# A change to a kernel

A Trainium2 kernel in Tile for eight cores. Each change is traced through the code before it is run; then its result is given, and at the end why.

## The reference

~~~python
import jax, jax.numpy as jnp
from jax import lax
import numpy as np
D_MODEL = 2048
BATCH = 1
SEQ = 256
DEPTH = 1
N_MIXERS = 2
N_A_LAYERS = (DEPTH + N_MIXERS - 1) // N_MIXERS
N_B_LAYERS = DEPTH // N_MIXERS
HGRN_EXPAND = 128
HGRN_HEADS = D_MODEL // HGRN_EXPAND
HGRN_KEY_DIM = HGRN_HEADS * HGRN_EXPAND
HGRN_HEAD_V = D_MODEL // HGRN_HEADS
CHUNK = 64
CONV_WIDTH = 3
FFN_DIM = 5632
EPS = 1e-6
kernel_name = "bidir_hgrn2_shortconv_convffn_hybrid"
def rmsnorm(x, w):
    x32 = x.astype(jnp.float32)
    y = x32 * lax.rsqrt(jnp.mean(x32 * x32, axis=-1, keepdims=True) + EPS)
    return (y * w.astype(jnp.float32)).astype(x.dtype)
def dwconv3(z, w):
    L = z.shape[1]
    zp = jnp.pad(z, ((0, 0), (1, 1), (0, 0)))
    return w[0] * zp[:, :L] + w[1] * zp[:, 1:L + 1] + w[2] * zp[:, 2:]
def chunked_gated_recurrence(q, k, log_f, v):
    N, H, L, K = q.shape
    V = v.shape[-1]
    n_chunks = L // CHUNK
    def to_chunks(t):
        return t.reshape(N, H, n_chunks, CHUNK, t.shape[-1]).transpose(2, 0, 1, 3, 4)
    causal_in_chunk = jnp.tril(jnp.ones((CHUNK, CHUNK), dtype=bool))[:, :, None]
    def step(S, inp):
        qi, ki, gi, vi = inp
        b = jnp.cumsum(gi, axis=2)
        inter = jnp.einsum('nhtk,nhkv->nhtv', qi * jnp.exp(b), S)
        diff = b[:, :, :, None, :] - b[:, :, None, :, :]
        decay = jnp.exp(jnp.where(causal_in_chunk, diff, -jnp.inf))
        scores = jnp.einsum('nhtk,nhsk,nhtsk->nhts', qi, ki, decay)
        intra = jnp.einsum('nhts,nhsv->nhtv', scores, vi)
        b_last = b[:, :, -1]
        k_dec = ki * jnp.exp(b_last[:, :, None, :] - b)
        S_new = jnp.exp(b_last)[..., None] * S + jnp.einsum('nhck,nhcv->nhkv', k_dec, vi)
        return S_new, inter + intra
    S0 = jnp.zeros((N, H, K, V), jnp.float32)
    _, o = lax.scan(step, S0, (to_chunks(q), to_chunks(k), to_chunks(log_f), to_chunks(v)))
    return o.transpose(1, 2, 0, 3, 4).reshape(N, H, L, V)
def hgrn2_mixer(h, w_in, w_out, g_norm_w, lb_fwd, lb_bwd):
    B_, L, _ = h.shape
    K, D = HGRN_KEY_DIM, D_MODEL
    u = h @ w_in
    q, f_f, f_b, v, g = jnp.split(u, [K, 2 * K, 3 * K, 3 * K + D], axis=-1)
    q = jax.nn.silu(q)
    def gates(f_raw, lb):
        f = lb + (1.0 - lb) * jax.nn.sigmoid(f_raw.astype(jnp.float32))
        return 1.0 - f, jnp.log(f)
    k_f, lf_f = gates(f_f, lb_fwd)
    k_b, lf_b = gates(f_b, lb_bwd)
    def heads(t, d):
        return t.reshape(t.shape[0], L, HGRN_HEADS, d).transpose(0, 2, 1, 3).astype(jnp.float32)
    rev = lambda t: t[:, ::-1]
    qs = heads(jnp.concatenate([q, rev(q)], axis=0), HGRN_EXPAND)
    ks = heads(jnp.concatenate([k_f, rev(k_b)], axis=0), HGRN_EXPAND)
    ls = heads(jnp.concatenate([lf_f, rev(lf_b)], axis=0), HGRN_EXPAND)
    vs = heads(jnp.concatenate([v, rev(v)], axis=0), HGRN_HEAD_V)
    o = chunked_gated_recurrence(qs, ks, ls, vs)
    o = o[:B_] + o[B_:, :, ::-1]
    o = o.transpose(0, 2, 1, 3)
    gh = g.reshape(B_, L, HGRN_HEADS, HGRN_HEAD_V)
    o = rmsnorm(o, g_norm_w) * jax.nn.silu(gh.astype(jnp.float32))
    return o.reshape(B_, L, D).astype(h.dtype) @ w_out
def short_conv_mixer(h, w_in, w_conv, w_out):
    u = h @ w_in
    gate_b, gate_c, x_in = jnp.split(u, 3, axis=-1)
    z = dwconv3(gate_c * x_in, w_conv)
    return (gate_b * z) @ w_out
def conv_ffn(h, w_in, w_conv, w_out):
    up = dwconv3(h @ w_in, w_conv)
    gate, val = jnp.split(up, 2, axis=-1)
    return (jax.nn.silu(gate) * val) @ w_out
def setup_float32(seed: int = 0) -> dict:
    key = jax.random.key(0)
    ks = jax.random.split(key, 16)
    D, K, F = D_MODEL, HGRN_KEY_DIM, FFN_DIM
    nrm = lambda k, shape, scale: jax.random.normal(k, shape, jnp.float32) * scale
    return {
        "x": nrm(ks[0], (BATCH, SEQ, D), 1.0),
        "hgrn_w_in": nrm(ks[1], (N_A_LAYERS, D, 3 * K + 2 * D), D ** -0.5),
        "hgrn_w_out": nrm(ks[2], (N_A_LAYERS, D, D), D ** -0.5),
        "hgrn_gnorm": 1.0 + nrm(ks[3], (N_A_LAYERS, HGRN_HEAD_V), 0.02),
        "hgrn_lower_bounds": nrm(ks[4], (2, N_A_LAYERS, K), 1.0),
        "sconv_w_in": nrm(ks[5], (N_B_LAYERS, D, 3 * D), D ** -0.5),
        "sconv_w_conv": nrm(ks[6], (N_B_LAYERS, CONV_WIDTH, D), CONV_WIDTH ** -0.5),
        "sconv_w_out": nrm(ks[7], (N_B_LAYERS, D, D), D ** -0.5),
        "ffn_w_in": nrm(ks[8], (DEPTH, D, 2 * F), D ** -0.5),
        "ffn_w_conv": nrm(ks[9], (DEPTH, CONV_WIDTH, 2 * F), CONV_WIDTH ** -0.5),
        "ffn_w_out": nrm(ks[10], (DEPTH, F, D), F ** -0.5),
        "norm_pre_mix": 1.0 + nrm(ks[11], (DEPTH, D), 0.02),
        "norm_post_mix": 1.0 + nrm(ks[12], (DEPTH, D), 0.02),
        "norm_pre_ffn": 1.0 + nrm(ks[13], (DEPTH, D), 0.02),
        "norm_post_ffn": 1.0 + nrm(ks[14], (DEPTH, D), 0.02),
    }
def reference_float32(x, hgrn_w_in, hgrn_w_out, hgrn_gnorm, hgrn_lower_bounds,
              sconv_w_in, sconv_w_conv, sconv_w_out,
              ffn_w_in, ffn_w_conv, ffn_w_out,
              norm_pre_mix, norm_post_mix, norm_pre_ffn, norm_post_ffn):
    lb = jnp.cumsum(jax.nn.softmax(hgrn_lower_bounds.astype(jnp.float32), axis=1), axis=1)
    lb = lb - lb[:, :1]
    for i in range(DEPTH):
        j = i // N_MIXERS
        h = rmsnorm(x, norm_pre_mix[i])
        if i % N_MIXERS == 0:
            m = hgrn2_mixer(h, hgrn_w_in[j], hgrn_w_out[j], hgrn_gnorm[j], lb[0, j], lb[1, j])
        else:
            m = short_conv_mixer(h, sconv_w_in[j], sconv_w_conv[j], sconv_w_out[j])
        x = x + rmsnorm(m, norm_post_mix[i])
        h = rmsnorm(x, norm_pre_ffn[i])
        x = x + rmsnorm(conv_ffn(h, ffn_w_in[i], ffn_w_conv[i], ffn_w_out[i]), norm_post_ffn[i])
    return x
_drawn_inputs = setup_float32
def setup_float32(seed=0):
    import zlib
    import numpy as np
    out = dict(_drawn_inputs(seed))
    spreads = {}
    factors = {'hgrn_gnorm': 3.392, 'norm_post_mix': 3.532, 'norm_pre_ffn': 3.352, 'norm_post_ffn': 4.829}
    for name, (base, spread) in spreads.items():
        noise = np.random.default_rng([zlib.crc32(name.encode()), seed]).standard_normal(out[name].shape)
        drawn = base * np.exp(spread * noise) if base else spread * noise
        out[name] = __import__('jax').numpy.asarray(drawn.astype(out[name].dtype))
    for name, factor in factors.items():
        out[name] = (out[name] * factor).astype(out[name].dtype)
    return out
def setup_inputs():
    return {k: jnp.asarray(v).astype(jnp.bfloat16) for k, v in setup_float32(0).items()}
def reference(**inputs):
    out = reference_float32(**{k: v.astype(jnp.float32) for k, v in inputs.items()})
    return jax.tree.map(lambda v: v.astype(jnp.bfloat16), out)
~~~

## The kernel

This version passes the check below. Parts that the changes do not touch are left out, as marked.

~~~python
import contextlib
import dataclasses
import ml_dtypes
import numpy as np
import concourse.bass as bass
import concourse.tile as tile
from concourse import mybir
BF = mybir.dt.bfloat16
F32 = mybir.dt.float32
AF = mybir.ActivationFunctionType
ALU = mybir.AluOpType
AX = mybir.AxisListType
GROUPS = [list(range(8))]
D = 2048
SEQ = 256
FFN = 5632
FL = FFN // 8
EPS = 1e-6
BIG = 1e19
HALVES = ((0, 129), (129, 127))
NJ = (65, 127)
JS = (2, 1)
LEVELS = ((0, 0), (1, 1), (2, 2), (3, 3), (5, 4), (6, 5), (7, 6))
NWARM = 7
HOLDS = ((), (17,), (21,), (19,))
def input_shard_spec():
    cores = ("core_a", "core_b", "hbm")
    return {
        "hgrn_w_out": (None, None, cores),
        "ffn_w_out": (None, None, cores),
        "norm_post_mix": (None, cores),
        "norm_post_ffn": (None, cores),
    }
# ... lines 34 to 36 left out
    def fill(slot, h, parity):
        for col in range(128):
            blk = col // h
            lo, hi = blk * h, blk * h + h
            odd = (blk % 2) if parity is None else parity
            out[(t >= lo) & (t <= col) if odd else (t > col) & (t < hi), slot, col] = 1.0
# ... lines 43 to 65 left out
def _parity_table():
    p = np.zeros((8, 128, 2), np.float32)
    for r in range(8):
        p[r, :, 0] = r % 2
        p[r, :, 1] = 1 - r % 2
    return p
def kernel(tc: tile.TileContext, ins: dict, outs: list) -> None:
# ... lines 73 to 84 left out
    mult, add = ALU.mult, ALU.add
    sync_edge = mybir.DependencyInfo(mybir.DependencyClass.Sync, mybir.DependencyReason.DATA)
    with (
        tc.tile_pool(name="const", bufs=1) as cst,
        tc.tile_pool(name="keep", bufs=1) as kp,
        tc.psum_pool(name="banks", bufs=1) as pp,
    ):
        turns = {}
        def bank(b, shape, dt, name):
            if not isinstance(b, int):
                turns[b] = turns.get(b, -1) + 1
                b = b[turns[b] % len(b)]
            return pp.tile(shape, dt, name=name, tag=f"bank{b}")
        ET = mybir.EngineType
        TR, DB, ZB, XB = (6, 7), (4, 5, 1), (3, 0, 4, 5, 1, 2), (6, 7, 4, 3, 5)
        ident = cst.tile([128, 128], BF, name="ident")
        rowsA = cst.tile([16, 128], BF, name="rowsA")
        rowsN = cst.tile([16, 128], BF, name="rowsN")
        rowsB = cst.tile([5, 128], BF, name="rowsB")
        rowsC = cst.tile([6, FL], BF, name="rowsC")
        segt = cst.tile([128, 2, 9, 128], BF, name="segt")
        mskt = cst.tile([128, 5 * 32 + 256], BF, name="mskt")
        nwb = cst.tile([128, 256], BF, name="nwb")
        par = cst.tile([128, 2], F32, name="par")
        epst = cst.tile([128, 1], F32, name="epst")
        dmask = cst.tile([128, 128], F32, name="dmask")
        mean1 = cst.tile([128, 1], BF, name="mean1")
        mean2 = cst.tile([128, 1], BF, name="mean2")
        onesb = cst.tile([128, 128], BF, name="onesb")
        onesf = cst.tile([128, 128], F32, name="onesf")
        zero = cst.tile([128, 512], BF, name="zero")
        colsA = cst.tile([128, 16], F32, name="colsA")
        colsN = cst.tile([128, 16], F32, name="colsN")
        colsB = cst.tile([128, 5], F32, name="colsB")
        w12 = cst.tile([128, 2], F32, name="w12")
        cols2 = cst.tile([128, 7, 6], F32, name="cols2")
        colsm = cst.tile([128, 3], F32, name="colsm")
        xT = kp.tile([128, 16, SEQ], BF, name="xT")
        xoT = kp.tile([128, 2, SEQ], BF, name="xoT")
        wO1 = kp.tile([128, 16, 256], BF, name="wO1")
        wFA = kp.tile([128, 16, 2, 384], BF, name="wFA")
        wFB = kp.tile([128, 16, 2, 320], BF, name="wFB")
        wFm = kp.tile([128, 16, 2, 64], BF, name="wFm")
        wG = kp.tile([128, 8, 5, 256], BF, name="wG")
        wG2 = kp.tile([128, 4, 256], BF, name="wG2")
        malls = [kp.tile([128, 2, 8, (T + 1) // 2 * 2], BF, name=f"mall{hf}") for hf, (_, T) in enumerate(HALVES)]
        stalls = [kp.tile([128, 8, 8], F32, name=f"stall{hf}") for hf in range(2)]
        stalla = kp.tile([128, 8, 2], F32, name="stalla")
        msta = kp.tile([128, 2], F32, name="msta")
        msts = [kp.tile([128, 2, 4], F32, name=f"mst{hf}") for hf in range(2)]
        mms = [kp.tile([128, 2, (T + 1) // 2 * 2], BF, name=f"mm{hf}") for hf, (_, T) in enumerate(HALVES)]
        sps = [kp.tile([128, 2, 4, T], BF, name=f"sp{hf}") for hf, (_, T) in enumerate(HALVES)]
        YS = (((0, 130), (128, 128)), ((0, 66), (66, 64), (128, 128)))
        yall = [[kp.tile([128, 8, n], BF, name=f"yall{hd}{i}") for i, (_, n) in enumerate(YS[hd])] for hd in range(2)]
        def rsqrt(dst, src, scale=1.0):
            return nc.scalar.activation(dst, src, AF.Abs_reciprocal_sqrt, scale=scale, bias=epst[0 : src.shape[0], :])
        def table(name):
            tc.keep_in_program_order(nc.scalar.preload_act_table_set(name))
        RSQRT = "abs_reciprocal_sqrt_and_small"
        xv = x2d.rearrange("(g p) d -> p g d", p=128)
        wv = w_in.rearrange("(c p) (s n) -> p c s n", p=128, s=5)
        def stat_mm(pst, hf, ct, ks, first):
            t0, T = HALVES[hf]
            nj = NJ[hf]
            for j in range(JS[hf]):
                lo = 0 if j == 0 else T - nj
                for k in ks:
                    nc.tensor.matmul(pst[0:nj, j, k : k + 1], sps[hf][:, ct, k, lo : lo + nj], (mean2 if k == 1 else mean1)[:], start=first and j == 0 and k == ks[0], stop=ct == 1, skip_group_check=True)
        def ffw(c, j):
            if j < 10:
                w, k = (wFA, j % 5) if j % 5 < 3 else (wFB, j % 5 - 3)
                return w[:, c, j // 5, k * 128 : k * 128 + 128]
            return wFm[:, c].rearrange("p s n -> p (s n)")
        def pair(jj):
            return (jj, jj + 5) if jj < 5 else (10,)
        T0 = HALVES[0][1]
        PARTS = ((0, 66), (66, T0 - 66))
        TA = T0
        pbs, bs = [], [kp.tile([128, TA], F32, name="b0")]
        def input_term(k, cs):
            for c in cs:
                if c == 0:
                    pbs.append(bank(4, [128, 136], F32, f"pb{k}"))
                nc.tensor.matmul(pbs[k][:, 0:TA], ffw(c, pair(k)[1]), xT[:, c, 0:TA], start=c == 0, stop=c == 15, skip_group_check=True)
        with tc.tile_pool(name="stage1", bufs=1) as s1:
            E = [[s1.tile([128, 3, n, 256], BF, name=f"E{i}{p}") for p, n in enumerate((4, 5))] for i in range(2)]
            wA = s1.tile([128, 16, 2, 256], BF, name="wA")
            wB = s1.tile([128, 16, 256], BF, name="wB")
            wC = s1.tile([128, 16, 2, 256], BF, name="wC")
            wCf = wC[:].rearrange("p c s n -> p (c s n)").rearrange("p (a g n) -> p a g n", a=2, g=2)
            xr = [wCf[:, 0, g, :] for g in range(2)]
            def load_x(eng, lo, n):
                eng.dma_start(wCf[:, 0, :, lo * 256 : (lo + n) * 256], xv[:, :, lo * 256 : (lo + n) * 256])
            def load_w(dst, s, i):
                nc.sync.dma_start(dst, wv[:, 4 * i : 4 * i + 4, s, bass.ds(pid * 256, 256)])
# ... lines 180 to 198 left out
            def hold(i, ins):
                tc.add_manual_dep(wfd[i].ins, ins.ins.name, sync_edge, reason="exchange first")
# ... lines 201 to 216 left out
            def pick(ap, h, odd):
                return ap.rearrange("p d (b two h) -> p d b two h", two=2, h=h)[:, :, :, odd, :]
# ... lines 219 to 228 left out
            xw0 = s1.tile([128, 16, SEQ], BF, name="xw0")
            ssqh = cst.tile([128, 2, 2], F32, name="ssqh")
            ssq0 = cst.tile([128, 2], F32, name="ssq0")
            r0 = cst.tile([128, 2], F32, name="r0")
            nr0 = cst.tile([128, 2], F32, name="nr0")
            wAf = wA[:].rearrange("p c s n -> p (c s n)")
            wBf = wB[:].rearrange("p c n -> p (c n)")
            L = wAf[:, 0:1024].rearrange("p (g n) -> p g n", g=2)
# ... lines 237 to 240 left out
            S = [s1.tile([128, 3, 256], BF, name=f"S{i}") for i in range(2)]
            dgr = s1.tile([128, 2, 128], BF, name="dgr")
            r0b = s1.tile([128, 256], F32, name="r0b")
            kd = s1.tile([128, 2, 256], BF, name="kd")
            AT = wBf[:, 1024:2048].rearrange("p (a b c) -> p a b c", a=2, b=2)
            spread = [s1.tile([128, 2, 4, 32], BF, name=f"spread{i}") for i in range(2)]
            comp = s1.tile([128, 2, 2, 32], BF, name="comp")
            sq = [s1.tile([128, 256], BF, name=f"sq{i}") for i in range(2)]
            rs = [scr[:, 2048 + 256 * i : 2304 + 256 * i] for i in range(2)]
            yt = [scr[:, 256 * i : 256 * i + 256] for i in range(2)]
            ysb = [s1.tile([128, SEQ], BF, name=f"ysb{i}") for i in range(2)]
            with tc.tile_pool(name="tmp", bufs=2) as tp:
# ... lines 253 to 256 left out
                def gates(cs):
                    for c in cs:
                        for g in range(2):
                            nc.tensor.matmul(pf[g][:], xw0[:, c, g * 128 : g * 128 + 128], wA[:, c].rearrange("p s n -> p (s n)"), start=c == 0, stop=c == 15)
                region = contextlib.ExitStack()
                region.enter_context(tc.manual_schedule(engines={ET.PE, ET.Activation, ET.DVE}))
                if True:
                    pts = []
                    def turn(k):
                        pt = bank(XB, [128, 2, 256], BF, "pt")
                        pts.append(pt)
                        for cc in range(2):
                            for g in range(2):
                                c = 2 * k + cc
                                nc.tensor.transpose(pt[:, cc, g * 128 : g * 128 + 128], xr[g][:, c * 128 : c * 128 + 128], ident[:])
                    def scaled_x(dst, cols, k):
                        for cc in range(2):
                            c = 2 * k + cc
                            nc.vector.tensor_scalar(dst[:, c, :], pts[k][:, cc, :], cols[:, c : c + 1], None, mult)
                    def columns(dst, rows, n):
                        p = bank(0, [128, 16], BF, "pr")
                        nc.tensor.transpose(p[:, 0:n], rows[:], ident[0:n, 0:n])
                        nc.vector.tensor_copy(dst[:], p[:, 0:n])
# ... lines 280 to 326 left out
                for i in range(16, len(wfd)):
                    tc.add_manual_dep(wfd[i].ins, wfd[i - (4 if i < 23 else 6 if i < 32 else 3)].ins.name, sync_edge, reason="short queue")
                es = {}
                def proj(dst, w, lo, hi):
                    for i in range(lo, hi):
                        c, hd = i // 2, i % 2
                        nc.tensor.matmul(dst[:, hd, :], w(c)[:, hd * 128 : hd * 128 + 128], xw0[:, c, :], start=i == 0, stop=c == 15, skip_group_check=True)
# ... lines 334 to 347 left out
                def scaled_v():
                    for hd, g, pv in vs_ready:
                        nc.scalar.mul(vs[:, g, hd * 128 : hd * 128 + 128], pv[:, g, :], r0[:, g : g + 1])
                    vs_ready.clear()
                left = [128]
                def fill(n, it=[]):
                    n = max(0, min(n, left[0]))
                    left[0] -= n
                    if not it:
                        it.append(work())
                    while n > 0:
                        n -= next(it[0])
                def scaled(i, ps):
                    zz, e = (scr[:, k : k + 512].rearrange("p (h n) -> p h n", h=2) for k in (512 * i, 2048 + 512 * i))
                    nc.vector.tensor_mul(zz, ps[:], r0b[:].unsqueeze(1).to_broadcast([128, 2, 256]))
                    return zz, e
                def silu_q():
                    zz, e = es["q"] = scaled(0, pq)
                    nc.scalar.activation(e, zz, AF.Exp, scale=-1.0)
                    nc.vector.tensor_scalar(e, e, BIG, 1.0, ALU.min, add)
                def Ev(hd, slot):
                    return E[hd][slot > 3][:, :, slot - 4 * (slot > 3), :]
                def decay(hd, i):
                    part, d, g = i // 4, i // 2 % 2, i % 2
                    lo, n = (4 + g, 4) if part else (1, 3)
                    pd = bank(DB, [128, 4, 128], F32, "pd")
                    nc.tensor.matmul(pd[:, 0:n], L[:, g, d * 256 + hd * 128 : d * 256 + hd * 128 + 128], segt[:, d, lo : lo + n, :], start=True, stop=True)
                    nc.scalar.activation(E[hd][part][:, 2 - 2 * d, lo - 4 * part : lo - 4 * part + n, g * 128 : g * 128 + 128], pd[:, 0:n], AF.Exp, scale=-1.0)
                def keys(hd):
                    pk = bank(TR, [128, 2, 256], BF, "pk")
                    for d in range(2):
                        for g in range(2):
                            nc.tensor.transpose(pk[:, 1 - d, g * 128 : g * 128 + 128], kr[:, g, d * 256 + hd * 128 : d * 256 + hd * 128 + 128], ident[:])
                    nc.vector.tensor_copy(S[hd][:, 0:3:2, :], pk[:])
                    nc.gpsimd.tensor_add(kd[:, hd, :], S[hd][:, 0, :], S[hd][:, 2, :])
                def queries(hd):
                    zz, e = es["q"]
                    nc.vector.tensor_mul(S[hd][:, 1, :], zz[:, hd], e[:, hd])
                def nearest(hd):
                    row = [128, 2, 256]
                    qb = S[hd][:, 1:2, :].to_broadcast(row)
                    v = Ev(hd, 0)
                    for odd in range(2):
                        nc.gpsimd.tensor_copy(pick(v[:, 1:2, :], 1, odd), pick(S[hd][:, 2 - 2 * odd : 3 - 2 * odd, :], 1, odd))
                    nc.vector.tensor_mul(v[:, 0:3:2, :], S[hd][:, 0:3:2, :], qb)
                    nc.vector.tensor_sub(v[:, 0:3:2, :], qb, v[:, 0:3:2, :])
                def fold(hd, part):
                    for slot, lvl in LEVELS[1:4] if part == 0 else LEVELS[4:]:
                        h = 1 << lvl
                        eng = nc.gpsimd if slot in (6, 7) else nc.vector
                        for odd in range(2):
                            o = slice(odd, odd + 2) if h < 32 else slice(0, 3, 2)
                            eng.tensor_mul(pick(Ev(hd, slot)[:, o, :], h, odd), pick(Ev(hd, slot)[:, 0:3:2, :], h, odd), pick(S[hd][:, 1 - odd : 3 - odd, :], h, odd))
                    if part:
                        for slot, odd in ((4, 0), (8, 1)):
                            c = odd * 128
                            nc.vector.tensor_mul(Ev(hd, slot)[:, 0:3:2, c : c + 128], Ev(hd, slot)[:, 0:3:2, c : c + 128], S[hd][:, 1 - odd : 3 - odd, c : c + 128])
# ... lines 405 to 417 left out
                def near_sum(hd, pc):
                    prod = tp.tile([128, 2, 5, 32], BF, name="prod", tag="prod")
                    nc.vector.tensor_mul(prod[:], pc[:], mskt[:, 0:160].rearrange("p (l t) -> p l t", t=32).unsqueeze(1).to_broadcast([128, 2, 5, 32]))
                    with nc.allow_low_precision("masked terms, one per row"):
                        nc.vector.tensor_reduce(comp[:, hd], prod[:].rearrange("p g l t -> p g t l"), AX.X, add)
                    nc.vector.tensor_mul(spread[hd][:], comp[:, hd].unsqueeze(2).to_broadcast([128, 2, 4, 32]), mskt[:, 288:416].rearrange("p (j t) -> p j t", j=4).unsqueeze(1).to_broadcast([128, 2, 4, 32]))
# ... lines 424 to 438 left out
                def far_copy(hd, pa):
                    nc.scalar.copy(AT[:, hd].rearrange("p a b -> p (a b)")[:, 128:384], pa[:].rearrange("p a b -> p (a b)")[:, 128:384])
                def far_sum(hd, pa):
                    paf = pa[:].rearrange("p a b -> p (a b)")
                    af = AT[:, hd].rearrange("p a b -> p (a b)")
                    ad = af.rearrange("p (a b) -> p a b", b=128)[:, 0:4:3, :]
                    pd_ = paf.rearrange("p (a b) -> p a b", b=128)[:, 0:4:3, :]
                    nc.vector.tensor_mul(ad, pd_, mskt[:, 160:288].unsqueeze(1).to_broadcast([128, 2, 128]))
                    nc.vector.tensor_add(ad, ad, spread[hd][:].rearrange("p g j t -> p g (j t)"))
                def heads_out(hd, sg, cs=slice(0, 256)):
                    nc.tensor.matmul(po[hd][:, cs], vs[:, sg, hd * 128 : hd * 128 + 128], AT[:, hd, sg, cs], start=sg == 0, stop=sg == 1, skip_group_check=True)
                def head_square(hd, cs=slice(0, 256)):
                    nc.scalar.activation(sq[hd][:, cs], po[hd][:, cs], AF.Square, scale=128**-0.5)
                def head_gate(hd, cs=slice(0, 256)):
                    nc.vector.scalar_tensor_tensor(yt[hd][:, cs], po[hd][:, cs], colsB[:, 4:5], Gt[:, hd, cs], mult, mult)
                def head_mean(hd, pn, cs=slice(0, 256)):
                    nc.tensor.matmul(pn[:, cs], onesb[:], sq[hd][:, cs], start=True, stop=True)
                def send_y(hd, i):
                    lo, n = YS[hd][i]
                    ya = yall[hd][i][:]
                    last = i == len(YS[hd]) - 1
                    y0 = 130 if last else lo
                    yi = nc.vector.tensor_mul(ysb[hd][:, y0 : lo + n], yt[hd][:, y0 : lo + n], rs[hd][:, y0 : lo + n])
                    for k in HOLDS[hd] if last else ():
                        hold(k, yi)
                    with tc.collective(replica_groups=GROUPS, shared_outs=[ya], sems=1, stream=f"y{hd}{i}") as cc:
                        inc = cc.remote_dma_broadcast_einops(ya, ysb[hd][:, lo : lo + n], remote_sem=cc.sems[0], repeat="R p t -> S p R t")
                        cc.wait_inc(cc.sems[0], inc, acquire=[ya])
                YC = (slice(0, 130), slice(130, 256))
                with region:
# ... lines 469 to 484 left out
                    for g in range(2):
                        nc.scalar.activation(uv[g], uv[g], AF.Exp, scale=-1.0)
                        if g == 0:
                            nc.scalar.copy(r0b[:], prb[:])
                        nc.vector.scalar_tensor_tensor(kr[:, g, :], ev[g], BIG, uv[g], ALU.min, mult)
                    wq = lambda c: wB[:, c, :]
                    pg = bank(0, [128, 2, 256], F32, "pg")
# ... lines 492 to 515 left out
                    for i in range(8):
                        fill(6 if i < 4 else 4)
                        decay(1, i)
                        if i == 3:
                            nearest(1)
                            fold(1, 0)
                    for hf, (t0, T) in enumerate(HALVES):
                        nc.gpsimd.tensor_mul(sps[hf][:, :, 3, :], xoT[:, :, t0 : t0 + T], xoT[:, :, t0 : t0 + T])
                    fill(64 - 128 + left[0])
# ... lines 525 to 564 left out
                    input_term(0, range(7, 16))
                    for i, cs in enumerate(YC):
                        pn = bank(TR, [128, 256], F32, "pn")
                        head_mean(1, pn, cs)
                        rsqrt(rs[1][:, cs], pn[:, cs])
                    pr2 = bank(0, [128, 7, 8], BF, "pr2")
                    for j in range(7):
                        lo = j * 128 if j < 6 else 576
                        n = min(128, FL - lo)
                        nc.tensor.transpose(pr2[0:n, j, 0:6], rowsC[:, lo : lo + n], ident[0:6, 0:6])
                    for k in range(3):
                        send_y(1, k)
                    nc.scalar.copy(bs[0][:], pbs[0][:, 0:TA])
                    nc.vector.tensor_copy(cols2[:, 0:5, :], pr2[:, 0:5, 0:6])
                    nc.vector.tensor_copy(colsm[0:64, :], pr2[0:64, 5, 0:6:2])
                    nc.vector.tensor_copy(colsm[64:128, :], pr2[64:128, 6, 1:6:2])
        with (
            tc.tile_pool(name="stage2", bufs=1) as s2,
            tc.tile_pool(name="tmp2", bufs=2) as tp,
        ):
            x1o = s2.tile([128, 2, SEQ], BF, name="x1o")
            z = s2.tile([128, 11, SEQ + 2], BF, name="z")
            acts, aalls = [], []
            for hf, (t0, T) in enumerate(HALVES):
                acts.append(s2.tile([128, 6, 128], BF, name=f"act{hf}"))
                aalls.append(s2.tile([128, 8, 6, 128], BF, name=f"aall{hf}"))
            if True:
                mws = [s2.tile([128, 2, T], BF, name=f"mw{hf}") for hf, (_, T) in enumerate(HALVES)]
                pms = [[bank(((1, 2), (3, 0))[hf][ct], [128, 136], F32, f"pm{hf}") for ct in range(2)] for hf in range(2)]
                def mview(hf):
                    return malls[hf][:, :, :, 0 : HALVES[hf][1]].rearrange("p h r t -> p r h t")
                def warm(n):
                    pw = bank(TR, [128, 512], F32, "pw")
                    for i in range(n):
                        nc.tensor.matmul(pw[:], zero[:, 0:128], zero[:], start=True, stop=True)
                def wout(head, hf, ct, rs=range(8), part=None):
                    t0, T = HALVES[hf]
                    ya, lo, a, n = yall[head][-1 if hf else 0], hf, 0, T
                    if part is not None:
                        ya, (a, n) = yall[1][part], PARTS[part]
                    for r in rs:
                        nc.tensor.matmul(pms[hf][ct][:, a : a + n], wO1[:, 2 * r + head, ct * 128 : ct * 128 + 128], ya[:, r, lo : lo + n], start=head + r == 0, stop=head == 1 and r == 7, skip_group_check=True)
                firsts, ahead = [], []
                def payload(hf, ct):
                    T = HALVES[hf][1]
                    msg = mms[hf][:, ct, 0:T]
                    if ct == 0:
                        firsts.append(nc.vector.tensor_scalar(msg, pms[hf][ct][:, 0:T], w12[:, ct : ct + 1], None, mult))
                    else:
                        late = nc.scalar.mul(msg, pms[hf][ct][:, 0:T], w12[:, ct : ct + 1])
                        tc.add_manual_dep(late.ins, (firsts[hf] if hf else ahead[0]).ins.name, sync_edge, reason="message order")
                def send_m(hf, ct, n):
                    mm, mall = mms[hf][:, ct : ct + n], malls[hf][:, ct : ct + n]
                    with tc.collective(replica_groups=GROUPS, shared_outs=[mall], sems=1, stream=f"m{hf}{ct}") as cc:
                        inc = cc.remote_dma_broadcast_einops(mall, mm, remote_sem=cc.sems[0], repeat="R p c t -> S p c R t")
                        cc.wait_inc(cc.sems[0], inc, acquire=[mall])
                def square(hf, ct):
                    pm = pms[hf][ct][:, 0 : HALVES[hf][1]]
                    nc.scalar.activation(sps[hf][:, ct, 0, :], pm, AF.Square)
                def weigh(hf, ct):
                    pm, wp = pms[hf][ct][:, 0 : HALVES[hf][1]], colsB[:, ct : ct + 1]
                    if ct == 0:
                        return nc.vector.tensor_scalar(mws[hf][:, ct, :], pm, wp, None, mult)
                    else:
                        nc.scalar.mul(mws[hf][:, ct, :], pm, wp)
                def cross(hf, ct):
                    t0, T = HALVES[hf]
                    sp, mw = sps[hf], mws[hf]
                    nc.vector.tensor_mul(sp[:, ct, 2, :], mw[:, ct, :], mw[:, ct, :])
                    nc.vector.tensor_mul(sp[:, ct, 1, :], mw[:, ct, :], xoT[:, ct, t0 : t0 + T])
                psts = {}
                def stats(hf, ks=range(4)):
                    psts[hf] = bank(TR, [128, 2, 4], F32, "pst")
                    for ct in range(2):
                        stat_mm(psts[hf], hf, ct, ks, ct == 0)
                def share(hf, early=False):
                    nj = NJ[hf]
                    mst, pst, stall = msts[hf], psts[hf], stalls[hf]
# ... lines 643 to 659 left out
                for hf, (t0, T) in enumerate(HALVES):
                    J, nj = JS[hf], NJ[hf]
                    st_.append(s2.tile([nj, J, 4], F32, name=f"st{hf}"))
                    rr_.append(s2.tile([nj, 2, J], F32, name=f"rr{hf}"))
                    dg1_.append(s2.tile([nj, J, nj], BF, name=f"dg1{hf}"))
                    dg2_.append(s2.tile([nj, J, nj], BF, name=f"dg2{hf}"))
                    r1b_.append(s2.tile([128, T], BF, name=f"r1b{hf}"))
                    r2s.append(s2.tile([128, T], F32, name=f"r2{hf}"))
                    h2s.append(s2.tile([128, 16, T], BF, name=f"h2{hf}"))
                def full_sum(hf):
                    nj = NJ[hf]
                    k0 = 1 - hf
                    return nc.vector.tensor_reduce(st_[hf][0:nj, :, k0:], stalls[hf][0:nj].rearrange("p r (j k) -> p j k r", j=2)[:, 0 : JS[hf], k0:], AX.X, add)
                def norm_a(hf):
                    t0, T = HALVES[hf]
                    nj = NJ[hf]
                    st, rr, dg1 = st_[hf], rr_[hf], dg1_[hf]
                    if hf == 0:
                        nc.vector.tensor_reduce(st[0:nj, :, 0], stalla[0:nj].rearrange("p r j -> p j r"), AX.X, add)
                    else:
                        full_sum(hf)
                    diag(dg1, hf, st[:, :, 0])
                    if hf:
                        rsqrt(rr[0:nj, 0, :], st[0:nj, :, 0])
                def diag(dg, hf, v):
                    nj = NJ[hf]
                    for j in range(JS[hf]):
                        nc.scalar.activation(dg[0:nj, j, 0:nj], dmask[0:nj, 0:nj], AF.Abs_reciprocal_sqrt, bias=v[0:nj, j : j + 1])
                def spread_out(hf, dg, ones):
                    t0, T = HALVES[hf]
                    nj = NJ[hf]
                    pb = bank(TR, [128, T], F32, "pb")
                    for j in range(JS[hf]):
                        lo = 0 if j == 0 else T - nj
                        nc.tensor.matmul(pb[:, lo : lo + nj], ones[0:nj, :], dg[0:nj, j, 0:nj], start=True, stop=True, skip_group_check=True)
                    return pb
                def norm_a2(hf):
                    pb = spread_out(hf, dg1_[hf], onesb)
                    if hf == 0:
                        first_piece(pb)
                    nc.scalar.copy(r1b_[hf][:], pb[:])
                def first_piece(pb):
                    for c in range(2):
                        nc.vector.tensor_mul(h2s[0][:, c, :], mview(0)[:, 0, c, :], pb[:])
                    for c in range(2):
                        nc.vector.tensor_add(h2s[0][:, c, :], h2s[0][:, c, :], xT[:, c, 0:T0])
                def norm_b(hf):
                    nj = NJ[hf]
                    st, rr = st_[hf], rr_[hf]
                    q1, q2 = rr[0:nj, 0, :], rr[0:nj, 1, :]
                    if hf == 0:
                        rsqrt(q1, st[0:nj, :, 0])
                        full_sum(0)
                    nc.gpsimd.tensor_mul(q2, st[0:nj, :, 2], q1)
                    nc.gpsimd.tensor_add(q2, q2, st[0:nj, :, 1])
                    nc.gpsimd.tensor_mul(q2, q2, q1)
                    nc.gpsimd.tensor_add(q2, q2, st[0:nj, :, 3])
                    diag(dg2_[hf], hf, rr[:, 1, :])
                def piece(hf, r, n, rb=None):
                    t0, T = HALVES[hf]
                    hv = h2s[hf][:, 2 * r : 2 * r + 2 * n, :]
                    nc.vector.tensor_mul(hv.rearrange("p (r h) t -> p r h t", h=2), mview(hf)[:, r : r + n], (rb or r1b_[hf])[:].unsqueeze(1).unsqueeze(1).to_broadcast([128, n, 2, T]))
                    nc.vector.tensor_add(hv, hv, xT[:, 2 * r : 2 * r + 2 * n, t0 : t0 + T])
                def resid(hf):
                    t0, T = HALVES[hf]
                    nc.gpsimd.tensor_mul(x1o[:, :, t0 : t0 + T], mws[hf][:], r1b_[hf][:].unsqueeze(1).to_broadcast([128, 2, T]))
                    nc.gpsimd.tensor_add(x1o[:, :, t0 : t0 + T], x1o[:, :, t0 : t0 + T], xoT[:, :, t0 : t0 + T])
                def norm_c(hf):
                    t0, T = HALVES[hf]
                    nj = NJ[hf]
                    pb = spread_out(hf, dg2_[hf], onesb)
                    nc.scalar.copy(r2s[hf][:], pb[:])
                def mixed(i):
                    nc.scalar.copy(wFm[:, 4 * i : 4 * i + 4], wFB[:, 4 * i : 4 * i + 4, :, 256:320])
                def tap(j, t):
                    return cols2[:, j % 5, 2 * t + j // 5 : 2 * t + j // 5 + 1] if j < 10 else colsm[:, t : t + 1]
                def glue(hf, jj):
# ... lines 737 to 739 left out
                    cv = [tp.tile([128, 2, 128], BF, name=f"cv{t}", tag=f"cv{t}", bufs=3) for t in range(3)]
                    for i, j in enumerate(js):
                        for t in range(2):
                            nc.scalar.mul(cv[t][:, i, :], z[:, j, a0 + t : a0 + t + 128], tap(j, t))
                        nc.vector.tensor_scalar(cv[2][:, i, :], z[:, j, a0 + 2 : a0 + 130], tap(j, 2), None, mult)
                    nc.vector.tensor_add(cv[0][:, 0:n], cv[0][:, 0:n], cv[1][:, 0:n])
                    nc.vector.tensor_add(cv[0][:, 0:n], cv[0][:, 0:n], cv[2][:, 0:n])
                    s = tp.tile([128, 128], BF, name="sg", tag="sg", bufs=3)
# ... lines 748 to 750 left out
                    else:
                        nc.scalar.activation(s[64:128, :], cv[0][0:64, 0, :], AF.Silu)
                        for i in range(2):
                            nc.vector.scalar_tensor_tensor(a[64 * i : 64 * i + 64, 5, :], s[64:128, :], par[64:128, 1 - i : 2 - i], cv[0][64:128, 0, :], mult, mult)
                def send(hf, j0, j1):
                    a, al = acts[hf], aalls[hf]
                    with tc.collective(replica_groups=GROUPS, shared_outs=[al[:, :, j0:j1, :]], sems=1, stream=f"a{hf}{j0}") as cc:
                        inc = cc.remote_dma_broadcast_einops(al[:, :, j0:j1, :], a[:, j0:j1, :], remote_sem=cc.sems[0], repeat="R p j t -> S p R j t")
                        cc.wait_inc(cc.sems[0], inc, acquire=[al[:, :, j0:j1, :]])
                def scale_rows(hf, jj, pz):
                    t0, T = HALVES[hf]
                    js = pair(jj)
                    n = len(js)
                    nc.vector.tensor_mul(z[:, js[0] : js[-1] + 1 : 5, 1 + t0 : 1 + t0 + T], pz[:, 0:n, 0:T], r2s[hf][:].unsqueeze(1).to_broadcast([128, n, T]))
                def up(hf, jj):
                    T = HALVES[hf][1]
                    pz = bank(ZB, [128, 2, 136], F32, "pz")
                    for i, j in enumerate(pair(jj)):
                        for c in range(16):
                            nc.tensor.matmul(pz[:, i, 0:T], ffw(c, j), h2s[hf][:, c, :], start=c + i == 0, stop=c == 15, skip_group_check=True)
                    scale_rows(hf, jj, pz)
                    glue(hf, jj)
                order = contextlib.ExitStack()
                order.enter_context(tc.manual_schedule(engines={ET.PE}))
                with tc.manual_schedule(engines={ET.Activation, ET.DVE}):
# ... lines 776 to 789 left out
                    stats(0, range(1))
                    share(0, True)
                    weigh(0, 1)
                    payload(0, 1)
# ... lines 794 to 808 left out
                    def mixer_term(ct, rs):
                        for r in rs:
                            nc.tensor.matmul(pa[:, 1, 0:TA], ffw(2 * r + ct, pair(0)[1]), mview(0)[:, r, ct, 0:TA], start=ct + r == 0, stop=ct == 1 and r == 7, skip_group_check=True)
                    mixer_term(0, range(8))
                    stats(0, range(1, 4))
# ... lines 814 to 819 left out
                    def part(cs):
                        for c in cs:
                            nc.tensor.matmul(pa[:, 0, 0:T0], ffw(c, pair(0)[0]), h2s[0][:, c, :], start=False, stop=c == 15, skip_group_check=True)
                            for k in range(2):
                                for i, j in enumerate(pair(1 + k)):
                                    nc.tensor.matmul(pz[k][:, i, 0:T0], ffw(c, j), h2s[0][:, c, :], start=c + i == 0, stop=c == 15, skip_group_check=True)
                    piece(0, 1, 1)
                    part(range(0, 2))
# ... lines 828 to 846 left out
                    za = s2.tile([128, TA], F32, name="za")
# ... lines 848 to 857 left out
                with order:
# ... lines 859 to 868 left out
                    a5s = [s2.tile([128, 4, 128], BF, name=f"a5{hf}") for hf in range(2)]
                    def merge(hf):
                        nc.vector.tensor_add(a5s[hf][:], aalls[hf][:, 0:8:2, 5, :], aalls[hf][:, 1:8:2, 5, :])
                    for jj in range(3):
                        up(1, jj)
                    x1r = s2.tile([128, 2, 256], BF, name="x1r")
                    x1all = s2.tile([128, 8, 2, 256], BF, name="x1all")
                    for g in range(2):
                        px = bank(TR, [128, 2, 128], BF, "px")
                        for ct in range(2):
                            nc.tensor.transpose(px[:, ct, :], x1o[:, ct, g * 128 : g * 128 + 128], ident[:])
                        nc.vector.tensor_copy(x1r[:, g, :], px[:].rearrange("p a b -> p (a b)"))
                    with tc.collective(replica_groups=GROUPS, shared_outs=[x1all[:]], sems=1, stream="x1") as cc:
                        inc = cc.remote_dma_broadcast_einops(x1all[:], x1r[:], remote_sem=cc.sems[0], repeat="R p g t -> S p R g t")
                        cc.wait_inc(cc.sems[0], inc, acquire=[x1all[:]])
                    send(1, 0, 3)
                    merge(0)
# ... lines 886 to 889 left out
                fins = [s2.tile([128, 2, 8, 65], F32, name=f"fin{hf}") for hf in range(2)]
                fms = s2.tile([128, 1], F32, name="fms")
                fss = s2.tile([128, 8, 1], F32, name="fss")
                bias = [s2.tile([128, 1], F32, name=f"bias{hf}") for hf in range(2)]
                r3s = [s2.tile([128, 1], F32, name=f"r3{hf}") for hf in range(2)]
                ov = out[0].rearrange("(g p) (r n) -> p g r n", p=128, r=8)
                def down(hf, cs, pf2, js):
                    al = aalls[hf]
                    for j in js:
                        for r in range(8 if j < 5 else 4):
                            if j < 5:
                                nc.tensor.matmul(pf2[:], al[:, r, j, :], wG[:, r, j, cs], start=j + r == 0, stop=False)
                            else:
                                nc.tensor.matmul(pf2[:], a5s[hf][:, r, :], wG2[:, r, cs], start=False, stop=r == 3)
                def ship(buf, msg, name, pat):
                    with tc.collective(replica_groups=GROUPS, shared_outs=[buf], sems=1, stream=name) as cc:
                        inc = cc.remote_dma_broadcast_einops(buf, msg, remote_sem=cc.sems[0], repeat=pat)
                        cc.wait_inc(cc.sems[0], inc, acquire=[buf])
                def power(hf, cs, pf2):
# ... lines 909 to 912 left out
                    msg = s2.tile([128, 1 + w], F32, name=f"msg{hf}{cs.start}")
                    fin = fins[hf][:, n]
                    jk = tp.tile([128, 128], BF, name="jk", tag="jk")
# ... lines 916 to 918 left out
                    if last:
                        tc.add_manual_dep(sqi.ins, sent[-1].ins.name, sync_edge, reason="message order")
# ... lines 921 to 924 left out
                def first_sum(hf):
                    v = fins[hf][:, 0 : 1 + hf, :, 0:1]
                    fs = nc.vector.tensor_reduce(bias[hf][:], v.rearrange("p n r o -> p (n r o)") if hf == 0 else v, AX.XYZW if False else AX.XYZ, add) if hf else nc.vector.tensor_reduce(bias[hf][:], fins[hf][:, 0, :, 0:1].rearrange("p r o -> p (r o)"), AX.X, add)
                    nc.vector.tensor_scalar(bias[hf][:], bias[hf][:], EPS, None, add)
                    for o in outs0[1:] if hf else ():
                        tc.add_manual_dep(o.ins, fs.ins.name, sync_edge, reason="exchange first")
                def finish(hf):
                    r3 = r3s[hf]
                    nc.vector.tensor_reduce(r3[:], (fss[:] if hf else fins[hf][:, 1, :, 0:1]).rearrange("p r o -> p (r o)"), AX.X, add)
                    nc.scalar.activation(r3[:], r3[:], AF.Abs_reciprocal_sqrt, bias=bias[hf][:])
                def combine(hf, between, final):
                    r3 = r3s[hf]
                    ob = tp.tile([128, 8, 256], BF, name="ob", tag="ob")
                    def scaled(eng, lo, hi):
                        eng(ob[:, lo:hi, :].rearrange("p r (n t) -> p n r t", n=2), fins[hf][:, :, lo:hi, 1:65].bitcast(BF), r3[:])
                    vmul = lambda o, i, sc: nc.vector.tensor_scalar(o, i, sc, None, mult)
                    def plus(eng, lo, hi):
                        eng.tensor_add(ob[:, lo:hi, :], ob[:, lo:hi, :], x1all[:, lo:hi, hf, :])
                    def store(lo, hi):
                        outs0.append(nc.sync.dma_start(ov[:, hf, lo:hi, :], ob[:, lo:hi, :]))
                    scaled(nc.scalar.mul, 7, 8)
                    scaled(nc.scalar.mul, 5, 7)
                    plus(nc.gpsimd, 7, 8)
                    for lo, hi in ((0, 2), (2, 4)):
                        scaled(vmul, lo, hi)
                        plus(nc.vector, lo, hi)
                        store(lo, hi)
                        if lo == 0:
                            between()
                    plus(nc.vector, 5, 7)
                    store(5, 8)
                    final()
                    pcs.extend(residual())
                    first_sum(1)
                    finish(1)
                    scaled(vmul, 4, 5)
                    plus(nc.vector, 4, 5)
                    store(4, 5)
                def residual():
                    pcs = [bank(TR, [128, 2, 256], F32, "pcs") for _ in range(2)]
                    for i in range(2):
                        nc.tensor.matmul(pcs[i][:], ident[:], x1all[:, 3 + 2 * i : 5 + 2 * i, 1, :], start=True, stop=False, skip_group_check=True)
                    return pcs
                def combine_last(pcs):
                    r3 = r3s[1]
                    ob = tp.tile([128, 8, 256], BF, name="ob", tag="ob")
                    dgo = s2.tile([128, 128], BF, name="dgo")
                    fv1 = fins[1][:, :, :, 1:65].bitcast(BF)
                    obv = ob[:].rearrange("p r (n t) -> p n r t", n=2)
                    def store(lo, hi):
                        return tc.keep_in_program_order(nc.sync.dma_start(ov[:, 1, lo:hi, :], ob[:, lo:hi, :]))
                    nc.vector.tensor_scalar(dgo[:], ident[:], r3[:], None, mult)
                    for i in range(2):
                        lo = 3 + 2 * i
                        for n in range(2):
                            nc.tensor.matmul(pcs[i][:, :, 128 * n : 128 * n + 128], dgo[:], fv1[:, n, lo : lo + 2, :], start=False, stop=n == 1, skip_group_check=True)
                    nc.gpsimd.tensor_scalar(obv[:, :, 7:8, :], fv1[:, :, 7:8, :], r3[:], None, mult)
                    nc.gpsimd.tensor_add(ob[:, 7:8, :], ob[:, 7:8, :], x1all[:, 7:8, 1, :])
                    rows = ((0, 1), (1, 3))
                    for lo, hi in rows:
                        nc.vector.tensor_scalar(obv[:, :, lo:hi, :], fv1[:, :, lo:hi, :], r3[:], None, mult)
                    for lo, hi in rows:
                        nc.vector.tensor_add(ob[:, lo:hi, :], ob[:, lo:hi, :], x1all[:, lo:hi, 1, :])
                        if lo == 0:
                            store(0, 1)
                    nc.scalar.copy(ob[:, 3:5, :], pcs[0][:])
                    store(1, 3)
                    store(3, 5)
                    nc.scalar.copy(ob[:, 5:7, :], pcs[1][:])
                    store(5, 8)
                with tc.manual_schedule(engines={ET.PE, ET.Activation, ET.DVE}):
                    outs0 = []
                    c0 = [slice(0, 128), slice(128, 256)]
                    c1 = [slice(0, 128), slice(128, 192), slice(192, 256)]
                    pf2 = [bank(TR, [128, 128], F32, "pf2") for _ in c0]
                    for js in (range(5), range(5, 6)):
                        for cs, pf in zip(c0, pf2):
                            down(0, cs, pf, js)
                    for cs, pf in zip(c0, pf2):
                        power(0, cs, pf)
                    merge(1)
                    p1 = [bank(ZB, [128, cs.stop - cs.start], F32, "pf2") for cs in c1]
                    for cs, pf in zip(c1, p1):
                        down(1, cs, pf, range(6))
                    first_sum(0)
                    finish(0)
                    power(1, c1[0], p1[0])
                    pcs = []
                    combine(0, lambda: power(1, c1[1], p1[1]), lambda: power(1, c1[2], p1[2]))
                    combine_last(pcs)
~~~

## The check

Each version is built for the chip and then run in the instruction-level simulator with its race detector on. The run must end, and the outputs must be finite and agree with the reference within bounds. A version can fail by a data race, a semaphore race, a deadlock, NaN or inf, wrong values, a read of memory that it has not written, or a refusal by the build. The simulator fills memory that was never written with NaN and refuses most reads of bytes that still belong to an earlier tile. Tile gives a tile its slot at its first write; tiles of one tag take their slots in the order in which the code first writes them, while other ready work may be reordered; a deadlock over slots is found when the kernel is built. The race detector takes semaphore waits and drains, with what follows from them, as order. Queue order serves between TensorE's matmuls and transposes, except in the row-tile case below; on another engine it does not order a compute instruction's write after an earlier compute instruction's read, whatever the distance. It also counts as data races, when nothing orders them, two engines on one PSUM bank and 32-partition quadrant, reads included; two matmuls from different row tiles of one tiling mode into one bank and quadrant; and two Pool instructions in which different Q7 cores both read or both write the same 16 partitions, the cores being counted from each operand's start partition. A wait on an engine's compute instruction covers its earlier compute instructions. Most reads of SBUF or PSUM bytes last written under another tensor's name are refused, padding included.

## Change 1, to the kernel above

~~~diff
--- before.py
+++ after.py
@@ -960,10 +960,12 @@
                     scaled(vmul, 4, 5)
                     plus(nc.vector, 4, 5)
                     store(4, 5)
+                PR = ((4, 5), (5, 7))
                 def residual():
                     pcs = [bank(TR, [128, 2, 256], F32, "pcs") for _ in range(2)]
-                    for i in range(2):
-                        nc.tensor.matmul(pcs[i][:], ident[:], x1all[:, 3 + 2 * i : 5 + 2 * i, 1, :], start=True, stop=False, skip_group_check=True)
+                    for i, (lo, hi) in enumerate(PR):
+                        nc.tensor.matmul(pcs[i][:, 0 : hi - lo, :], ident[:], x1all[:, lo:hi, 1, :], start=True, stop=False, skip_group_check=True)
+                    nc.tensor.matmul(pcs[0][:, 1, 128:256], ident[:], x1all[:, 7, 1, 128:256], start=True, stop=False, skip_group_check=True)
                     return pcs
                 def combine_last(pcs):
                     r3 = r3s[1]
@@ -974,21 +976,22 @@
                     def store(lo, hi):
                         return tc.keep_in_program_order(nc.sync.dma_start(ov[:, 1, lo:hi, :], ob[:, lo:hi, :]))
                     nc.vector.tensor_scalar(dgo[:], ident[:], r3[:], None, mult)
-                    for i in range(2):
-                        lo = 3 + 2 * i
+                    for i, (lo, hi) in enumerate(PR):
                         for n in range(2):
-                            nc.tensor.matmul(pcs[i][:, :, 128 * n : 128 * n + 128], dgo[:], fv1[:, n, lo : lo + 2, :], start=False, stop=n == 1, skip_group_check=True)
-                    nc.gpsimd.tensor_scalar(obv[:, :, 7:8, :], fv1[:, :, 7:8, :], r3[:], None, mult)
-                    nc.gpsimd.tensor_add(ob[:, 7:8, :], ob[:, 7:8, :], x1all[:, 7:8, 1, :])
-                    rows = ((0, 1), (1, 3))
-                    for lo, hi in rows:
-                        nc.vector.tensor_scalar(obv[:, :, lo:hi, :], fv1[:, :, lo:hi, :], r3[:], None, mult)
-                    for lo, hi in rows:
-                        nc.vector.tensor_add(ob[:, lo:hi, :], ob[:, lo:hi, :], x1all[:, lo:hi, 1, :])
-                        if lo == 0:
-                            store(0, 1)
-                    nc.scalar.copy(ob[:, 3:5, :], pcs[0][:])
-                    store(1, 3)
+                            nc.tensor.matmul(pcs[i][:, 0 : hi - lo, 128 * n : 128 * n + 128], dgo[:], fv1[:, n, lo:hi, :], start=False, stop=n == 1, skip_group_check=True)
+                        if i == 0:
+                            nc.tensor.matmul(pcs[0][:, 1, 128:256], dgo[:], fv1[:, 1, 7, :], start=False, stop=True, skip_group_check=True)
+                    x1v = x1all[:, :, 1, :].rearrange("p r (n t) -> p n r t", n=2)
+                    def fused(r):
+                        nc.vector.scalar_tensor_tensor(obv[:, :, r, :], fv1[:, :, r, :], r3[:], x1v[:, :, r, :], mult, add)
+                    nc.gpsimd.tensor_scalar(obv[:, 0, 7, :], fv1[:, 0, 7, :], r3[:], None, mult)
+                    nc.gpsimd.tensor_add(obv[:, 0, 7, :], obv[:, 0, 7, :], x1v[:, 0, 7, :])
+                    for r in range(4):
+                        fused(r)
+                        if r in (0, 2):
+                            store(r // 2, r + 1)
+                    nc.scalar.copy(ob[:, 4:5, :], pcs[0][:, 0:1, :])
+                    nc.scalar.copy(obv[:, 1, 7, :], pcs[0][:, 1, 128:256])
                     store(3, 5)
                     nc.scalar.copy(ob[:, 5:7, :], pcs[1][:])
                     store(5, 8)
~~~

### Trace

1. Diff by hunk.
 - New `PR = ((4, 5), (5, 7))`, rows held in `pcs[0]` and `pcs[1]`.
 - `residual()`: `pcs[0][:, 0:1, :]` gets row 4, `pcs[1][:, 0:2, :]` gets rows 5 and 6, and a third matmul with `start=True` puts the second half of row 7 into `pcs[0][:, 1, 128:256]`.
 - `combine_last`: `dgo` matmuls follow `PR`, plus one for row 7's second half.
 - New view `x1v` and helper `fused(r)` on DVE for rows 0 to 3. Pool now handles only row 7's first half.
 - Stores stay (0,1), (1,3), (3,5), (5,8). ACT copies row 4, row 7's second half and rows 5 and 6. No semaphore or pool tag changes.

2. Size and bank of `pcs`. Each is `[128, 2, 256]` F32, 2 × 256 × 4 = 2048 bytes per partition, exactly one PSUM bank. Both come from `bank(TR, ...)` with TR = (6, 7), two consecutive turns, so they take two different banks. The tile count and shape are as before, so the slots turn as before.

3. Shapes in `residual()`. For i=0, lo, hi = 4, 5: out `[128, 1, 256]`, moving `x1all[:, 4:5, 1, :]` `[128, 1, 256]`. For i=1, lo, hi = 5, 7: out `[128, 2, 256]`, moving `[128, 2, 256]`, 512 columns, within one bank. The third: out `[128, 128]`, moving `x1all[:, 7, 1, 128:256]` `[128, 128]`. The contraction is 128 partitions with `ident` in each. All legal; `x1all` is filled by the "x1" collective under its own name.

4. Written bits of the bank of `pcs[0]`. Does the second `start=True` in that bank disturb the first group? The Trainium skill's PSUM page states that a `first_mm` matmul clears the bits, not the data, over the whole 2 KiB bank times the quadrants it writes, whichever bytes it writes. Run by hand, columns 0 to 511 of the bank of `pcs[0]`, all four quadrants:
 - i=0, `start=True`, columns 0 to 255: every bit of the bank cleared, then bits 0 to 255 set; data = x1 row 4.
 - i=1 goes to the other bank, no effect here.
 - third, `start=True`, columns 384 to 511: every bit cleared again, bits 384 to 511 set; data there = x1 row 7, second half. Columns 0 to 255 keep x1 row 4 as data, but their bits are now clear.

5. The accumulating side. `combine_last` issues, for i=0, n=0, `nc.tensor.matmul(pcs[i][:, 0 : hi - lo, 128 * n : 128 * n + 128], dgo[:], fv1[:, n, lo:hi, :], start=False, ...)`: columns 0 to 127, bits clear, so the product overwrites rather than adds. For n=1: columns 128 to 255, bits clear, overwrites again. After both, columns 0 to 255 hold r3 times the FFN term of row 4 only. The matmul for `fv1[:, 1, 7, :]` on columns 384 to 511 finds bits set and adds, so row 7's second half is right. For i=1, both `dgo` matmuls find all 512 bits set in the other bank, from the single `start=True` there, and add.

6. Does any line re-seed row 4 or add x1 elsewhere? `nc.scalar.copy(ob[:, 4:5, :], pcs[0][:, 0:1, :])` copies straight to `ob`, and `store(3, 5)` sends it. No `tensor_add` touches row 4 in `combine_last`. Could PE order place the third seed before the first? The PE is inside `manual_schedule(engines={ET.PE, ...})`, so the code order stands; were the third matmul first, the first seed would clear row 7's bits instead and lose that half. `skip_group_check=True` means no group check is asked for. The other multi-group banks of this kernel, such as `stat_mm` with `start=first and j == 0 and k == ks[0]` and `up` with `start=c + i == 0`, use one `start` per bank, consistent with this rule.

7. Size of the error. The row 4 block is 256 of 2048 output columns for tokens 128 to 255, one sixteenth of the output. x1 is x plus a normalised mixer term scaled by about 3.5, so its rms is about 3.7, against an FFN term of about 4.8. Losing it from a sixteenth of the elements gives about 0.25 × 3.7 / 6.1, near 15 % relative error in norm. That is finite and far beyond bf16 rounding.

8. `fused(r)`: operands `obv[:, :, r, :]`, `fv1[:, :, r, :]`, `x1v[:, :, r, :]`, each `[128, 2, 128]`, with `r3` `[128, 1]` F32 as the scalar. All lie in SBUF from partition 0, so two SBUF inputs start in one quadrant. `x1v` splits 256 into n=2 by t=128, matching `obv`. `r3` is written by ACT in `finish(1)`, and Tile tracks that dependence.

9. Rows covered: r = 0, 1, 2, 3 on DVE; r=0 gives store(0, 1), r=2 gives store(1, 3); row 3 by DVE and row 4 by ACT before store(3, 5); rows 5 and 6 by ACT, row 7 by Pool (n=0) and ACT (n=1) before store(5, 8). Every byte of `ob` is written before its store.

10. Pool: `obv[:, 0, 7, :]` is `[128, 128]`, written, then read in place and added to `x1v[:, 0, 7, :]`. All operands start at partition 0, so each Q7 core stays in its 16 partitions. Pool and ACT write disjoint halves of row 7.

11. ACT and PE in the bank of `pcs[0]`: columns 256 to 383 are never written and never read, since the ACT copies take `[:, 0:1, :]` and `[:, 1, 128:256]`. So no unwritten PSUM is read. The copies depend on the `dgo` matmuls through the tile, and Tile serialises two engines on one bank.

12. Weighing. One fault is certain on every schedule that keeps the written PE order: the second `start=True` in the bank of `pcs[0]` clears row 4's written bits, and the `dgo` product then replaces x1. No race, hang, unwritten read or illegal operand turned up. The forecast is finite but wrong values in output columns 1024 to 1279 of the last 128 tokens.

Verdict before the run: it gives wrong values (chance of passing: 3 in 100).

### Result

The version gave wrong values.

~~~text
AssertionError: relative error 1.519793e-01 > 2e-2
assert 0.15197928819360493 < 0.02
~~~

## Why change 1 failed

Another version passed the same check. Against the failing version:

~~~diff
--- before.py
+++ after.py
@@ -963,9 +963,8 @@
                 PR = ((4, 5), (5, 7))
                 def residual():
                     pcs = [bank(TR, [128, 2, 256], F32, "pcs") for _ in range(2)]
-                    for i, (lo, hi) in enumerate(PR):
-                        nc.tensor.matmul(pcs[i][:, 0 : hi - lo, :], ident[:], x1all[:, lo:hi, 1, :], start=True, stop=False, skip_group_check=True)
-                    nc.tensor.matmul(pcs[0][:, 1, 128:256], ident[:], x1all[:, 7, 1, 128:256], start=True, stop=False, skip_group_check=True)
+                    for i, rows in enumerate((slice(4, 8, 3), slice(5, 7))):
+                        nc.tensor.matmul(pcs[i][:], ident[:], x1all[:, rows, 1, :], start=True, stop=False, skip_group_check=True)
                     return pcs
                 def combine_last(pcs):
                     r3 = r3s[1]
~~~

The seed of `pcs[0]` is written by two matmuls that both open a group in one bank. In the failing `residual()`, `pcs[0][:, 0:1, :]` takes x1 row 4 with `start=True`; then `nc.tensor.matmul(pcs[0][:, 1, 128:256], ident[:], x1all[:, 7, 1, 128:256], start=True, ...)` opens again.

The deciding rule is on the Trainium skill's PSUM page: a `first_mm` matmul clears the written bits, not the data, of the whole 2 KiB bank in the quadrants it writes. The tile is exactly one bank, so columns 0 to 255 keep x1 but lose their bits. The later `dgo` matmuls with `start=False` then overwrite there. Output row 4 of the last 128 tokens is the normalised FFN term without x1: one sixteenth of the output. With x1 near rms 3.7 and the output near 6, that gives about 0.15, which fits the message's 0.152; the message names no location, but the two versions differ only in how `pcs[0]` is seeded, so the place follows from the code and this size.

The repair seeds rows 4 and 7 with one matmul over `slice(4, 8, 3)`, so the bank sees a single `start=True` and all 512 bits stay set. This cures the fault. A chip would be harmed too: the page gives the rule as measured on trn2, with wrong sums and no error (not run there).

The trace in hindsight. The forecast was right. Steps 4 and 5 decided it: the second `start=True` clears the bits of columns 0 to 255, and the `start=False` products overwrite. Recounted: 2 × 256 × 4 = 2048 bytes, one bank; 256 of 2048 columns for 128 of 256 tokens, one sixteenth; 0.25 × 3.7 / 6.1 = 0.152, against 0.15198. No step that bears on the failure is false. Step 6 overstates a side remark, that the other multi-group banks use one `start`: `spread_out` with `hf` 0 issues two `start=True` matmuls into the bank of `pb`, which is harmless because each is a whole group and nothing accumulates there. Step 6 rested on `manual_schedule` keeping the printed PE order, and the size fits only that order: the reverse would lose only row 7's half, about 0.107. So the result supports the printed order. The passing version keeps the `fused` rows, the Pool half row and the ACT copies, which settles steps 8 to 10 for the check, and of step 11 the order of the copies; its seed also writes columns 256 to 383, so it does not test that those stay unwritten and unread.

To carry over. When a change splits the seeding of a PSUM tile into several matmuls, count the `start=True` matmuls per bank and quadrant before the accumulating ones: a second one makes later `start=False` products overwrite the first seed, even in disjoint columns.
